# A change to a kernel

A Trainium2 kernel in Tile. Each change is traced through the code before it is run; then its result is given, and at the end why.

## The inputs

From the reference program:

~~~python
D_MODEL = 1024
BATCH = 1
SEQ = 256
DEPTH = 2
DEEPNORM_ALPHA = (2 * DEPTH) ** 0.25
DEEPNORM_BETA = (8 * DEPTH) ** -0.25
LN_EPS = 1e-5
RMS_EPS = 1e-6
NUM_BUCKETS = 32
REL_MAX_DIST = 2048
REL_HEADS = 4
GDN_HEADS = 6
GDN_DK = 128
GDN_DV = 128
GDN_CONV = 4
GDN_CHUNK = 64
GDN_QK = GDN_HEADS * GDN_DK
GDN_V = GDN_HEADS * GDN_DV
SWA_CONFIGS = ((128, 1), (512, 4), (2048, 16))
SWA_GROUPS = len(SWA_CONFIGS)
SWA_HEADS = 4
SWA_HEAD_DIM = 64
SWA_BLOCK = 128
SWA_QKV = SWA_GROUPS * SWA_HEADS * SWA_HEAD_DIM
SWA_OUT = SWA_HEADS * SWA_HEAD_DIM
DIFF_HEADS = 4
DIFF_HEAD_DIM = 64
DIFF_QK = DIFF_HEADS * 2 * DIFF_HEAD_DIM
DIFF_V = DIFF_HEADS * 2 * DIFF_HEAD_DIM
Q_BLOCK = 128
GLA_HEADS = 4
GLA_DK = 64
GLA_DV = 128
GLA_GATE_RANK = 16
GLA_GATE_TAU = 16.0
GLA_CHUNK = 64
GLA_QK = GLA_HEADS * GLA_DK
GLA_V = GLA_HEADS * GLA_DV
D_FF = 2816
FFN_CONV = 3
EVEN_SIZES = (GDN_QK, GDN_QK, GDN_V, GDN_V, GDN_HEADS, GDN_HEADS, SWA_QKV, SWA_QKV, SWA_QKV)
N_MIXERS = 2
def setup_inputs(seed=0):
    out = dict(first_inputs(seed))
    for name, value in second_inputs(seed + 1).items():
        if name != "x":
            out[name + "_2"] = value
    return out
def setup_inputs(seed=0):
    import zlib
    import numpy as np
    out = dict(_drawn_inputs(seed))
    spreads = {}
    factors = {'gdn_norm_w': 3.852,
     'diff_lambda': 3.701,
     'diff_norm_w': 2.851,
     'gla_b_gate': 3.303,
     'gla_norm_w': 3.129,
     'ffn_conv_b': 2.767,
     'ret_gn_g_2': 8.0,
     'router_b_2': 4.097}
    for name, (base, spread) in spreads.items():
        noise = np.random.default_rng([zlib.crc32(name.encode()), seed]).standard_normal(out[name].shape)
        drawn = base * np.exp(spread * noise) if base else spread * noise
        out[name] = jnp.asarray(drawn.astype(out[name].dtype))
    for name, factor in factors.items():
        out[name] = (out[name] * factor).astype(out[name].dtype)
    return out
~~~

## The kernel

This version passes the check below. Parts that the changes do not touch are left out, as marked.

~~~python
import math
from contextlib import ExitStack, contextmanager
from itertools import zip_longest
import numpy as np
import concourse.bass as bass
import concourse.tile as tile
from concourse import mybir
F32 = mybir.dt.float32
F32R = mybir.dt.float32r
I32 = mybir.dt.int32
BF16 = mybir.dt.bfloat16
U8 = mybir.dt.uint8
AF = mybir.ActivationFunctionType
ALU = mybir.AluOpType
AX = mybir.AxisListType
PSUM = bass.MemoryType.PSUM
DRAM = bass.MemoryType.DRAM
P = 128
S = 256
NT = S // P
D = 1024
KD = D // P
D_FF = 2816
NFF = D_FF // P
LN_EPS = 1e-5
RMS_EPS = 1e-6
ALPHA = 4.0 ** 0.25
BIG = 1e30
GDN_H = 6
SWA_H = 4
# ... lines 31 to 36 stand in the diff
LAM_INIT = 0.8 - 0.6 * math.exp(-0.3 * 1)
def _consts():
    f = np.float32
    k = np.arange(P)[:, None]
    i = np.arange(P)[None, :]
    parts = {}
    parts["U"] = (k <= i)
    parts["U16"] = (k <= i) / 16.0
# ... lines 45 to 53 left out
    for g, m in enumerate((
# ... lines 55 to 62 left out
    parts["iota64"] = np.broadcast_to(np.arange(64, dtype=f)[None, :], (P, 64))
# ... lines 64 to 70 left out
    off, cols, pos = {}, [], 0
    for n, a in parts.items():
        a = np.asarray(a, f)
        off[n] = (pos, a.shape[1])
        pos += a.shape[1]
        cols.append(a)
# ... lines 77 to 90 left out
    return cf, off, np.ascontiguousarray(ci).view(np.int32), np.ascontiguousarray(oh)
CF, CFO, CI, OH = _consts()
class Chain:
    def __init__(self, gen, slot, ready=None, done=None):
        self.gen, self.slot, self.ready, self.done = gen, slot, ready, done
class Net:
    AHEAD_L = 5
    AHEAD_S = 2
    def __init__(self, ctx, tc, T, log=None):
        self.ctx, self.tc, self.nc, self.T = ctx, tc, tc.nc, T
        nc = self.nc
        e = ctx.enter_context
# ... lines 103 to 109 stand in the diff
        self.act = e(tc.tile_pool(name="act", bufs=1))
        self.sm = e(tc.tile_pool(name="sm", bufs=4))
        self.pmm = e(tc.tile_pool(name="pmm", bufs=3, space=PSUM))
        self.dram = e(tc.tile_pool(name="dram", bufs=1, space=DRAM))
        self.wq = self.wr = self.lnlast = None
        self.n = 0
        self.flip = 0
        self.defers = []
        self.flags = set()
        self.mhalf = self.const.tile([P, 8], F32, name="mhalf")
        nc.gpsimd.memset(self.mhalf, -0.5)
        self.ones = self.const.tile([P, P], F32, name="ones")
        nc.vector.memset(self.ones, 1.0)
        self.ident = self.const.tile([P, P], F32, name="ident")
        nc.gpsimd.memset(self.ident, 0.0)
        nc.gpsimd.affine_select(
            self.ident, self.ident, pattern=[[-1, P]], compare_op=ALU.not_equal,
            fill=1.0, base=0, channel_multiplier=1,
        )
    @contextmanager
    def segment(self, ny):
        with self.tc.tile_pool(name=self.nm("hl"), bufs=3) as self.hl, \
                self.tc.tile_pool(name=self.nm("yp"), bufs=ny) as self.yp, \
                self.tc.tile_pool(name=self.nm("lp"), bufs=1) as self.lp, ExitStack() as self.xps:
            self.xp = self.xps.enter_context(self.tc.tile_pool(name=self.nm("xp"), bufs=1))
            yield
            if self.rec:
                self.ends.append(len(self.splits))
    def nm(self, s):
        self.n += 1
        return f"{s}_{self.n}"
    def defer(self, fn, ticks=1):
        self.defers.append([ticks, fn])
    def tick(self):
        run = []
        for d in self.defers:
            d[0] -= 1
            if d[0] < 0:
                run.append(d)
# ... lines 149 to 151 left out
    def flush(self):
        while self.defers:
            self.tick()
    def drive(self, filler=None, chains=(), per=1):
        pend, active = list(chains), []
        alive = filler is not None
        def fill(n):
            nonlocal alive
            for _ in range(n):
# ... lines 161 to 168 left out
        while True:
            busy = {c.slot for c in active}
# ... lines 171 to 209 left out
    def bank(self):
        return self.pmm.tile([P, 512], F32, tag="mm", name=self.nm("ps"))
    def psum_phase(self, **tags):
        assert sum(tags.values()) <= 5
        self.pcn = tags
        return self.tc.tile_pool(name=self.nm("pph"), bufs=1, space=PSUM)
    def cb(self, tag):
        return self.pc.tile([P, 512], F32, tag=tag, bufs=self.pcn[tag], name=self.nm("pc"))
    def copy(self, out, in_):
        self.flip ^= 1
        if self.flip:
            self.nc.scalar.activation(out, in_, AF.Copy)
        else:
            self.nc.vector.tensor_copy(out, in_)
    def hilo(self, hi, lo, src):
        self.nc.scalar.activation(hi, src, AF.Copy)
        self.nc.vector.tensor_tensor(lo, src, hi.bitcast(F32), op=ALU.subtract)
    def rsqrt(self, out, v, n):
        self.nc.gpsimd.tensor_tensor(out, v, self.mhalf[:, :n], op=ALU.pow)
    def lnset(self, name="natural_log_exp_and_others"):
        self.tc.keep_in_program_order(self.nc.scalar.preload_act_table_set(name))
    @contextmanager
    def ordered(self, *engines):
# ... lines 233 to 235 left out
        last = {}
        for i in list(bb[n:]):
            if i.engine in engines:
                if i.engine in last:
                    self.tc.add_manual_dep(
                        i, last[i.engine],
                        mybir.DependencyInfo(mybir.DependencyClass.NoSync, mybir.DependencyReason.DATA),
                        reason="ordered")
                last[i.engine] = i.name
    def bcast_row(self, pool, src_row, n, tag):
        nc = self.nc
        t = pool.tile([P, n], F32, tag=tag, name=self.nm("bc"), bufs=1)
        r = self.lp.tile([P, D], F32, tag="row", bufs=1, name=self.nm("row"))
# ... lines 249 to 251 left out
    def cols(self, pool, src, n, m, tag):
        r = self.lp.tile([P, D], F32, tag="row", bufs=1, name=self.nm("cr"))[:, : m * P]
        r = r.rearrange("p (m c) -> p m c", m=m)
        for a, b, sr in src:
            self.nc.gpsimd.dma_start(r[:n, a:b, :], sr)
        return self.cols_of(pool, r, n, m, tag)
    def cols_of(self, pool, r, n, m, tag):
        ps = self.bank()
        o = pool.tile([P, m, n], F32, tag=tag, name=self.nm("cc"), bufs=1)
        for j in range(m):
            self.nc.tensor.transpose(ps[:, j * n : j * n + n], r[:n, j, :], self.ident[:n, :n])
        self.nc.vector.tensor_copy(o.rearrange("p m n -> p (m n)"), ps[:, : m * n])
        return o
    def bcast_dma(self, out, src, q):
        q.dma_start(out, bass.AP(tensor=src.tensor, offset=src.offset, ap=[[0, P], [1, out.shape[1]]]))
    def wload(self, src, shape, ring="w"):
# ... lines 268 to 274 stand in the diff
            self._loads_to(i + self.AHEAD_L)
# ... lines 276 to 283 stand in the diff
            t = pool.tile([P, 2048], F32, tag="w", name=self.nm("w"))
# ... lines 285 to 291 stand in the diff
        return self.ltile[i]
    def wsplit(self, i, cut=lambda v: v):
        j = self.si
        self.si += 1
        if self.rec:
            self.splits.append((i, cut))
        self._splits_to(j if self.rec else j + self.AHEAD_S, j)
        return self.stile.pop(j)
    def _splits_to(self, last, j):
        if not self.rec:
            last = min(last, next(e for e in self.ends if e > j) - 1)
        while self.snext <= last:
            i, cut = self.splits[self.snext]
            self._loads_to(i)
            v = cut(self.ltile[i])
            a, n = v.shape[1], int(np.prod(v.shape[1:]))
            h = self.hl.tile([P, 1024], F32R, tag="wh", name=self.nm("wh"))[:, :n]
            l = self.hl.tile([P, 1024], F32R, tag="wl", name=self.nm("wl"))[:, :n]
            if len(v.shape) == 4:
                s = lambda u: u.rearrange("p (a c b) -> p a c b", a=a, c=v.shape[2])
# ... lines 312 to 314 left out
            if len(v.shape) == 3:
                self.hilo(h, l, v)
            self.stile[self.snext] = (h, l)
# ... lines 318 to 324 left out
    def mm3(self, ps, lh, ll, rh, rl, first, last):
        mm = self.nc.tensor.matmul
        mm(ps, lh, rh, start=first, stop=False)
        mm(ps, lh, rl, start=False, stop=False)
        mm(ps, ll, rh, start=False, stop=last)
    def newxT(self):
        xh = self.xp.tile([P, KD, S], F32R, tag="xh", name=self.nm("xh"))
        xl = self.xp.tile([P, KD, S], F32R, tag="xl", name=self.nm("xl"))
        return xh, xl
    def build_xT(self, xn, cols=None, fill=None):
        nc = self.nc
        xh, xl = self.newxT()
        with self.tc.tile_pool(name=self.nm("bx"), bufs=2) as bp:
            for t in range(NT):
                if fill is not None:
                    self.drive(fill[t])
                for b in range(0, KD, 4):
                    ps = self.bank()
                    for j in range(4):
                        nc.tensor.transpose(ps[:, j * P : j * P + P],
                                            xn[:, t, (b + j) * P : (b + j + 1) * P], self.ident)
                    v = lambda u: u[:, b : b + 4, t * P : t * P + P]
                    lo = nc.vector
                    src = ps.rearrange("p (j c) -> p j c", j=4)
                    if cols is not None:
                        s_ = bp.tile([P, 4, P], F32, tag="bx", name=self.nm("bx"))
                        for j in range(4):
                            self.affine(s_[:, j, :], src[:, j, :], cols, b + j, j % 2)
                        src = s_
# ... lines 354 to 370 left out
        ps = self.bank()[:, :S]
        wh, wl = self.wsplit(piece, cut)
        ps = ps[: wh.shape[2]]
# ... lines 374 to 379 left out
    def projN(self, piece, c, x, post, first=False):
# ... lines 381 to 388 left out
        for k0, t in order:
# ... lines 390 to 414 left out
    def outproj(self, wd, ys, acc, n):
        last = []
# ... lines 417 to 442 left out
    def outproj_ln(self, wd, ys, x, gate=None):
        if gate is not None:
            self.xps.close()
            self.wqs = ExitStack()
            self.wq = self.wqs.enter_context(self.tc.tile_pool(
                name=self.nm("wq"), bufs=NQ, side=bass.opposite_side(self.tc.default_side)))
        with self.tc.tile_pool(name=self.nm("op"), bufs=1) as op, self.psum_phase(acc=4, x=1) as self.pc:
            if gate is not None:
                gate = self.ada_gate(op, gate)
            acc = self.newacc()
# ... lines 453 to 459 left out
        T, q = self.T, self.nc.gpsimd
# ... lines 461 to 467 left out
        ps = self.bank()
# ... lines 469 to 482 left out
    def ln_cols(self, s, i, j, ada=None):
        tt = self.nc.vector.tensor_tensor
# ... lines 485 to 487 left out
        sc, sh = self.adac[:, ada, 8:16], self.adac[:, ada, :8]
# ... lines 489 to 493 left out
    def ln_fix(self, rows, x, s, i, j, c=0, n=D):
        nc = self.nc
        x = x[:, :, c : c + n]
        for m, op in ((0, ALU.mult), (1, ALU.add)):
            src = self.T[("ln_g", "ln_b")[m] + ("", "_2")[s]][i, j : j + 1, c : c + n]
# ... lines 499 to 504 left out
    def ln_sums(self, tmp, x, acc, gate, paced, away):
        nc = self.nc
        V = nc.vector
# ... lines 508 to 522 left out
        def end(t):
# ... lines 524 to 551 left out
    def ln(self, tmp, x, acc, gate=None, end=None, paced=True):
# ... lines 553 to 560 left out
        if end is not None:
            (g, b), out = end
            V, G = nc.vector, nc.gpsimd
            for t, h in ((0, 1), (0, 0), (1, 0), (1, 1)):
                sl = slice(h * 512, h * 512 + 512)
# ... lines 566 to 591 left out
    def silu2(self, out, y, tmp):
        self.nc.scalar.activation(tmp, y, AF.Tanh, scale=0.5)
        self.nc.vector.scalar_tensor_tensor(out, tmp, 1.0, y, op0=ALU.add, op1=ALU.mult)
    def ffn(self, layer, xn, x):
        nc, T = self.nc, self.T
# ... lines 597 to 599 left out
        with self.tc.tile_pool(name=self.nm("ffn"), bufs=2) as fp, self.psum_phase(acc=4, x=1) as self.pc:
            acc = self.newacc()
# ... lines 602 to 604 left out
            cw = fp.tile([P, 4, n2], F32, name="ffcw", bufs=1)
            nc.vector.tensor_copy(cw[:, :, :NFF], ct[:, :, :NFF])
            nc.vector.tensor_scalar(cw[:, :, NFF:], ct[:, :, NFF:], 0.5, None, op0=ALU.mult)
            def unit(f, ws):
                o = (f % 2) * P
                ys = [fp.tile([P, S], F32, tag=f"ffy{s}", name=self.nm("ffy")) for s in range(2)]
# ... lines 611 to 623 left out
            def work():
                pend = []
                for f in range(NFF):
                    if f % 2 == 0:
                        ws = [self.wload(wup[:, :, s, f * P : f * P + 2 * P], [P, KD, 2 * P]) for s in range(2)]
                        wd = self.wload(wdn[:, f : f + 2, :], [P, 2, D])
# ... lines 630 to 639 left out
        nc, T = self.nc, self.T
        rel = self.rel = self.fst.tile([P, SWA_H, 256], F32, name="relT")
        tmp = pool.tile([P, 6, P], F32, tag="spT", name=self.nm("relA"), bufs=1).rearrange("p a b -> p (a b)")
        oh, line = tmp[:32, :384], tmp[:SWA_H, 384:]
# ... lines 644 to 652 left out
        ps = self.bank()
# ... lines 654 to 672 left out
        nc.vector.tensor_reduce(m, sc, axis=AX.X, op=ALU.max, negate=True)
# ... lines 674 to 685 left out
    def even_mixer(self, xn, n_ada=0):
        nc, T, tc = self.nc, self.T, self.tc
# ... lines 688 to 691 left out
        with tc.tile_pool(name="em", bufs=2) as gp, self.psum_phase(c0=2, c1=2, x=1) as self.pc:
# ... lines 693 to 847 left out
        nc, T = self.nc, self.T
# ... lines 849 to 858 left out
        ps = self.bank()
# ... lines 860 to 877 left out
        for _ in range(12):
            yield
        ps = self.bank()
# ... lines 881 to 899 left out
        tt, stt, ts = nc.vector.tensor_tensor, nc.vector.scalar_tensor_tensor, nc.vector.tensor_scalar
        mm = nc.tensor.matmul
        c = gs["c"]
        self.flags.add(("go", h))
        bank = lambda: self.cb(f"c{h % 2}")
        if h % 2 == 0:
            gs["on", h] = (gp.tile([P, NT, 2 * P], F32, tag="gon", name=self.nm("gon")),
                           self.sm.tile([P, NT, 2], F32, tag="goss", name=self.nm("goss")))
        on, ss = gs["on", h - h % 2]
# ... lines 909 to 969 left out
        ps = bank()
# ... lines 971 to 998 left out
        pd = bank()
# ... lines 1000 to 1008 left out
        pd = bank()
# ... lines 1010 to 1015 left out
        po = bank()
# ... lines 1017 to 1043 left out
    def odd_mixer(self, x, xn, n_ada=0):
        nc, T, tc = self.nc, self.T, self.tc
        win = T["w_in_odd"][0].rearrange("(k p) c -> p k c", p=P)
        fl = self.flags
        tt, stt = nc.vector.tensor_tensor, nc.vector.scalar_tensor_tensor
        mm = nc.tensor.matmul
        act = nc.scalar.activation
        with tc.tile_pool(name="om", bufs=2) as op, self.psum_phase(d0=1, d1=1, g=3) as self.pc:
# ... lines 1052 to 1295 left out
        for _ in range(min(n, len(self.adaq))):
# ... lines 1297 to 1327 left out
    def sb_attention(self, x, xn):
        nc, T, tc = self.nc, self.T, self.tc
        win = T["sb_w_in_2"][0].rearrange("(k p) c -> p k c", p=P)
        fl = self.flags
        mm, act = nc.tensor.matmul, nc.scalar.activation
        tt, stt = nc.vector.tensor_tensor, nc.vector.scalar_tensor_tensor
        ys = [None] * 8
        with tc.tile_pool(name="sb", bufs=2) as sp, self.psum_phase(z0=2, z1=2, o=1) as self.pc:
            one = lambda shape, nm: sp.tile(shape, F32, name=nm, bufs=1)
# ... lines 1337 to 1363 left out
            def pair(b):
                zs = [self.cb(f"z{b % 2}") for _ in range(2)]
                for kt in range(2):
                    for e in range(2):
                        sl = slice(e * 64, e * 64 + 64)
# ... lines 1369 to 1393 left out
                po = self.cb("o")
# ... lines 1395 to 1411 left out
    def rot_tables(self, pool):
        nc, T = self.nc, self.T
        ts, stt, act = nc.vector.tensor_scalar, nc.vector.scalar_tensor_tensor, nc.scalar.activation
# ... lines 1415 to 1419 left out
        src = T["positions_2"]
# ... lines 1421 to 1424 left out
        ts(ang, ang, fr, None, op0=ALU.mult)
# ... lines 1426 to 1434 left out
        for nmt, sh in (("rotc", 0.25), ("rots", 0.0)):
# ... lines 1436 to 1446 left out
    def retention(self, x, xn):
        nc, T, tc = self.nc, self.T, self.tc
        win = T["ret_w_in_2"][0].rearrange("(k p) c -> p k c", p=P)
        fl = self.flags
        mm, tt, ts = nc.tensor.matmul, nc.vector.tensor_tensor, nc.vector.tensor_scalar
        ys = [None] * 16
        with tc.tile_pool(name="rt", bufs=2) as rp, self.psum_phase(r=2, o=3) as self.pc:
# ... lines 1454 to 1492 left out
            def pair(hp):
                q, k, v = st[hp, 0], st[hp, 1], st["v", hp]
                pss = [self.cb("r") for _ in range(2)]
                for kt in range(2):
                    for a in range(2):
                        for e in range(2):
                            sl = slice(e * 64, e * 64 + 64)
# ... lines 1500 to 1510 left out
                for e in range(2):
                    po = self.cb("o")
# ... lines 1513 to 1527 left out
                for e in range(2):
                    while ("rg", hp, e) not in fl:
                        yield
                    for t in range(NT):
                        i = 2 * e + t
                        sl = slice(e * 256, e * 256 + 256)
# ... lines 1534 to 1555 left out
    def router(self, mp, hT):
        nc, T = self.nc, self.T
        tt, stt, ts = nc.vector.tensor_tensor, nc.vector.scalar_tensor_tensor, nc.vector.tensor_scalar
        red = nc.vector.tensor_reduce
        mm = nc.tensor.matmul
        E = N_EXP
        new = lambda n, *s: mp.tile([P, NT, *s], F32, tag="r_" + n, name=self.nm("r" + n), bufs=1)
        rw, rb, cst = self.moe_c
        ps = self.bank()
# ... lines 1565 to 1569 left out
        ps = self.bank()
# ... lines 1571 to 1575 left out
        l4, G = lg.rearrange("p t (g c) -> p (t g) c", c=4), NT * 4
        g4 = lambda v: v.rearrange("p (t g) -> p t g", t=NT)
        one = lambda v: v[:, :, None].to_broadcast([P, G, 4])
# ... lines 1579 to 1581 left out
        mx, pr, sm = new("mx", 1), new("pr", E + 8), new("sm", 1)
# ... lines 1583 to 1587 left out
        red(mx, g4(v1), axis=AX.X, op=ALU.max)
        tt(v2, v2, lx, op=ALU.max)
# ... lines 1590 to 1593 left out
        w2, w1 = tile("w2", G), tile("w1", G)
        tt(w2, v2, v1, op=ALU.subtract)
        nc.scalar.activation(w2, w2, AF.Exp)
        rk = cst["rk4"]
        def first(oh, v, m, r, n):
            b4 = lambda u: u[:, :, None].to_broadcast([P, n, 4])
            tt(oh, v, b4(m), op=ALU.is_ge)
            yield
            tt(oh, oh, rk[:, None, :].to_broadcast([P, n, 4]), op=ALU.mult)
            yield
            red(r, oh, axis=AX.X, op=ALU.max)
# ... lines 1605 to 1607 left out
        def groups():
            red(sm, pr[:, :, :E], axis=AX.X, op=ALU.add)
# ... lines 1610 to 1612 left out
            tt(pr[:, :, E:], pr[:, :, E:], bc(sm, 8), op=ALU.mult)
            yield
            tt(gs, pr[:, :, E : E + 4], pr[:, :, E + 4 :], op=ALU.add)
            yield
            red(gm, gs, axis=AX.X, op=ALU.max)
            yield
            yield from first(og, gs, gm, tile("gr", NT), NT)
        def members():
            yield from first(o1, l4, v1, tile("r1", G), G)
            stt(l4, o1, -BIG * 100.0, l4, op0=ALU.mult, op1=ALU.add)
            yield
            yield from first(o2, l4, v2, tile("r2", G), G)
            tt(sel, o1, o2, op=ALU.add)
            yield
        def weights():
            ts(w1, w2, 1.0, None, op0=ALU.add)
# ... lines 1629 to 1634 left out
        o1, o2, sel = tile("o1", G, 4), tile("o2", G, 4), tile("sel", G, 4)
        comb = new("comb", E)
        for _ in zip_longest(members(), groups(), weights()):
            pass
        ob = one(og.rearrange("p t g -> p (t g)"))
        s16 = lambda v: v.rearrange("p (t g) c -> p t (g c)", t=NT)
        c4 = comb.rearrange("p t (g c) -> p (t g) c", c=4)
        sb = tile("sb", NT, E, dt=BF16)
        tt(sb.rearrange("p t (g c) -> p (t g) c", c=4), sel, ob, op=ALU.mult)
        tt(sel, sel, ob, op=ALU.mult)
        tt(o1, o1, one(w1), op=ALU.mult)
        tt(o2, o2, one(w2), op=ALU.mult)
        tt(o1, o1, o2, op=ALU.add)
        tt(c4, o1, ob, op=ALU.mult)
        ps = self.bank()
        mm(ps[:, : 2 * E], cst["Lst16"], sb.rearrange("p t e -> p (t e)"), start=True, stop=False)
        mm(ps[:, E : 2 * E], cst["ones16"], sb[:, 0, :], start=False, stop=True)
        for t in range(NT):
            mm(ps[:, 2 * E : 3 * E], cst["ones16"], sb[:, t, :], start=t == 0, stop=t == 1)
# ... lines 1654 to 1669 stand in the diff
        nc.gpsimd.memset(rw, 0.0)
        nc.gpsimd.dma_start(rw[:, :, :N_EXP], T["router_w_2"].rearrange("(k p) e -> p k e", p=P))
        rb = pool.tile([P, N_EXP], F32, name="rbias")
        src = T["router_b_2"]
        nc.gpsimd.dma_start(rb, bass.AP(tensor=src.tensor, offset=src.offset, ap=[[0, P], [1, N_EXP]]))
        cst = self.cload(pool, "iota64", "rk16", "rk4", "sel16")
        cst.update(self.cload(pool, "Lst"))
        for n, v in (("Lst", cst["Lst"]), ("ones", self.ones)):
            cst[n + "16"] = pool.tile([P, P], BF16, name=n + "16")
            nc.gpsimd.tensor_copy(cst[n + "16"], v)
        self.moe_c = rw, rb, cst
    def moe(self, layer, xn, out=None):
        nc, T, tc = self.nc, self.T, self.tc
        tt, stt, ts = nc.vector.tensor_tensor, nc.vector.scalar_tensor_tensor, nc.vector.tensor_scalar
        mm = nc.tensor.matmul
        ia = 2 * layer + 1
# ... lines 1686 to 1713 stand in the diff
                for b in range(0, KD, 4):
                    ps = self.bank()
                    for j in range(4):
                        nc.tensor.transpose(ps[:, j * P : j * P + P], xn[:, t, (b + j) * P : (b + j + 1) * P],
# ... lines 1718 to 1739 stand in the diff
                            mm(ps[:, k * P : k * P + P], xn[:, t, (4 * a + k) * P : (4 * a + k + 1) * P],
                               pef[:, t, :], start=t == 0, stop=t == 1)
# ... lines 1742 to 1881 stand in the diff
    pass
def network(tc, T, log):
    with ExitStack() as ctx:
        net = Net(ctx, tc, T, log)
        nc = net.nc
        x = net.newx()
        net.lnset("exp_and_others")
        for t in range(NT):
            nc.sync.dma_start(x[:, t, :], T["x"][0][t * P : t * P + P, :])
        with net.segment(8), tc.tile_pool(name="fst", bufs=1) as net.fst:
            ada2 = lambda: [net.ada(n) for n in N_ADA[2:4]]
            for layer in range(2):
                if layer == 0:
                    ys = net.even_mixer(x, N_ADA[0])
                    net.outproj_ln(T["w_out_even"][0], ys, x)
                else:
                    ys = net.odd_mixer(xT, x, N_ADA[1])
                    net.outproj_ln(T["w_out_odd"][0], ys, x)
                xT = net.build_xT(x, net.ln_cols(0, layer, 0), ada2())
                net.ffn(layer, x, xT)
                if layer == 0:
                    xT = net.build_xT(x, net.ln_cols(0, layer, 1), ada2())
        mc = ctx.enter_context(tc.tile_pool(name="mc", bufs=1))
        net.moe_consts(mc)
        with net.segment(8):
            net.drive(net.ada(48))
            xT = net.build_xT(x, net.ln_cols(0, 1, 1, 0))
            ys = net.sb_attention(xT, x)
            net.outproj_ln(T["sb_w_out_2"][0], ys, x, 0)
        net.moe(0, x)
        with net.segment(16):
            xT = net.build_xT(x, net.ln_cols(1, 0, 1, 2))
            ys = net.retention(xT, x)
            net.outproj_ln(T["ret_w_out_2"][0], ys, x, 2)
        net.moe(1, x, T["out"][0].rearrange("(t p) d -> p t d", p=P))
        if net.rec:
            raise _Recorded((net.loads, net.splits, net.ends))
_CONSTS = {"cf": CF, "ci": CI, "oh": OH}
def kernel(**inputs):
# ... lines 1921 to 1923 left out
    def build(log):
        nc = bacc.Bacc("TRN2", target_bir_lowering=False, num_devices=1)
        T = {
            n: nc.dram_tensor(f"in_{n}_dram", a.shape, mybir.dt.from_np(a.dtype), kind="ExternalInput").ap()
            for n, a in arrays.items()
        }
        T["out"] = nc.dram_tensor("out_0_dram", (1, S, D), F32, kind="ExternalOutput").ap()
# ... lines 1931 to 1940 left out
~~~

## The check

Each version is built for the chip and then run in the instruction-level simulator with its race detector on. The run must end, and the outputs must be finite and agree with the reference within bounds. A version can fail by a data race, a semaphore race, a deadlock, NaN or inf, wrong values, a read of memory that it has not written, or a refusal by the build. The simulator fills memory that was never written with NaN and refuses most reads of bytes that still belong to an earlier tile. Tile gives a tile its slot at its first write; tiles of one tag take their slots in the order in which the code first writes them, while other ready work may be reordered; a deadlock over slots is found when the kernel is built.

## Change 1, to the kernel above

~~~diff
--- before.py
+++ after.py
@@ -31,6 +31,7 @@
 GRP = 3
 RET_H = 8
 N_EXP = 16
+NX = 7
 NW, NQ, NR = 6, 8, 4
 N_ADA = (18, 17, 3, 0)
 TP_MID, TP_LO = 0.0019350051879882812, 3.01991598195675e-07
@@ -103,7 +104,7 @@
         self.rec = log is None
         self.loads, self.splits, self.ends = ([], [], []) if log is None else log
         self.li = self.si = self.lnext = self.snext = 0
-        self.ltile, self.stile = {}, {}
+        self.ltile, self.stile, self.dyn = {}, {}, {}
         self.byname = {a.tensor.name: a.tensor for a in T.values()}
         self.const = e(tc.tile_pool(name="const", bufs=1))
         self.wp = e(tc.tile_pool(name="wp", bufs=NW))
@@ -268,7 +269,8 @@
         i = self.li
         self.li += 1
         if self.rec:
-            self.loads.append((src.tensor.name, src.offset, [list(a) for a in src.ap], shape, ring))
+            at = src if isinstance(src, tuple) else (src.tensor.name, src.offset, [list(a) for a in src.ap])
+            self.loads.append((at, shape, ring))
         if self.rec:
             self._loads_to(i)
         else:
@@ -276,8 +278,10 @@
         return i
     def _loads_to(self, i):
         while self.lnext <= min(i, len(self.loads) - 1):
-            name, off, ap, shape, ring = self.loads[self.lnext]
+            src, shape, ring = self.loads[self.lnext]
             if ring == "wq" and self.wq is None or ring == "wr" and self.wr is None:
+                break
+            if src[0] == "dynamic" and src not in self.dyn:
                 break
             n = int(np.prod(shape[1:]))
             pool = {"w": self.wp, "wq": self.wq, "wr": self.wr}[ring]
@@ -285,7 +289,11 @@
             v = t[:, :n]
             if len(shape) == 3:
                 v = v.rearrange("p (a b) -> p a b", a=shape[1])
-            self.nc.sync.dma_start(v, bass.AP(tensor=self.byname[name], offset=off, ap=ap))
+            if src[0] == "dynamic":
+                src = self.dyn[src]()
+            else:
+                src = bass.AP(tensor=self.byname[src[0]], offset=src[1], ap=src[2])
+            self.nc.sync.dma_start(v, src)
             self.ltile[self.lnext] = v
             self.lnext += 1
     def wtile(self, i):
@@ -1654,16 +1662,47 @@
         slot = new("slot", E)
         stt(slot, ps[:, : 2 * E].rearrange("p (t e) -> p t e", t=NT), 1000.0, s16(sel), op0=ALU.add, op1=ALU.mult)
         ts(slot, slot, -1000.0, None, op0=ALU.add)
-        cnt = mp.tile([P, 8], F32, name=self.nm("cnt"), bufs=1, tag="r_cnt")
-        ex8 = mp.tile([P, 3, 8], F32, name=self.nm("ex8"), bufs=1, tag="r_ex8")
-        exi = mp.tile([P, 8], I32, name=self.nm("exi"), bufs=1, tag="r_exi")
-        red(cnt, ps[:, 2 * E : 3 * E].rearrange("p (a b) -> p a b", b=2), axis=AX.X, op=ALU.max)
-        for r in range(3):
-            ts(ex8[:, r, :], cnt, 64.0 * (r + 1), None, op0=ALU.is_gt)
-        tt(ex8[:, 0, :], ex8[:, 0, :], ex8[:, 1, :], op=ALU.add)
-        tt(ex8[:, 0, :], ex8[:, 0, :], ex8[:, 2, :], op=ALU.add)
-        nc.vector.tensor_copy(exi, ex8[:, 0, :])
-        return slot, comb, exi
+        cnt = mp.tile([P, E], F32, name=self.nm("cnt"), bufs=1, tag="r_cnt")
+        nc.vector.tensor_copy(cnt, ps[:, 2 * E : 3 * E])
+        return slot, comb, cnt
+    def extra_units(self, mp, cnt):
+        nc = self.nc
+        E = N_EXP
+        G = nc.vector
+        tt, ts = G.tensor_tensor, G.tensor_scalar
+        io = self.moe_c[2]["iota64"]
+        tile = lambda n, *s, dt=F32: mp.tile([P, *s], dt, tag="u_" + n, name=self.nm("u" + n), bufs=1)
+        x, y, one = tile("x", E), tile("y", E), tile("one", E)
+        ts(x, cnt, 64.0, None, op0=ALU.is_gt)
+        for r in (2, 3):
+            ts(y, cnt, 64.0 * r, None, op0=ALU.is_gt)
+            tt(x, x, y, op=ALU.add)
+        c = [tile("c0", E), tile("c1", E)]
+        G.tensor_copy(c[0], x)
+        s = 1
+        while s < E:
+            G.tensor_copy(c[1][:, :s], c[0][:, :s])
+            tt(c[1][:, s:], c[0][:, s:], c[0][:, : E - s], op=ALU.add)
+            c.reverse()
+            s *= 2
+        c = c[0]
+        b = lambda v: v[:, None, :].to_broadcast([P, NX, E])
+        iu = io[:, :NX, None].to_broadcast([P, NX, E])
+        m, w = tile("m", NX, E), tile("w", NX, E)
+        tt(m, b(c), iu, op=ALU.is_gt)
+        tt(x, c, x, op=ALU.subtract)
+        tt(w, b(x), iu, op=ALU.is_le)
+        tt(m, m, w, op=ALU.mult)
+        off, ex, exi = tile("off", NX), tile("ex", NX + 1), tile("exi", NX + 1, dt=I32)
+        tt(w, m, b(x), op=ALU.mult)
+        nc.vector.tensor_reduce(off, w, axis=AX.X, op=ALU.add)
+        tt(off, off, io[:, :NX], op=ALU.subtract)
+        ts(off, off, 64.0, -64.0, op0=ALU.mult, op1=ALU.add)
+        tt(w, m, b(io[:, :E]), op=ALU.mult)
+        nc.vector.tensor_reduce(ex[:, :NX], w, axis=AX.X, op=ALU.add)
+        G.tensor_copy(ex[:, NX:], c[:, E - 1 :])
+        G.tensor_copy(exi, ex)
+        return m, off, exi
     def moe_consts(self, pool):
         T, nc = self.T, self.nc
         rw = pool.tile([P, KD, 32], F32, name="rw")
@@ -1686,28 +1725,36 @@
         scale, shift = self.adac[:, ia, 8:16], self.adac[:, ia, :8]
         cols = self.ln_cols(1, layer, 0, ia)
         cst = self.moe_c[2]
-        wg = T["moe_w_gate_2"][layer].rearrange("e (k p) f -> e p k f", p=P)
-        wu = T["moe_w_up_2"][layer].rearrange("e (k p) f -> e p k f", p=P)
-        wd = T["moe_w_down_2"][layer].rearrange("e (k p) d -> e p k d", p=P)
+        dram = [T[f"moe_w_{n}_2"][layer] for n in ("gate", "up", "down")]
+        wg, wu, wd = (w.rearrange("e (k p) f -> e p k f", p=P) for w in dram)
         NP = N_EXP // 2
         with self.wqs, tc.tile_pool(name=self.nm("wr"), bufs=NR) as self.wr, \
                 tc.tile_pool(name=self.nm("moe"), bufs=1) as mp, \
                 self.psum_phase(acc=4, x=1) as self.pc:
             pieces, nload, NB = {}, 0, NQ + NW + NR
+            def part(u, m, a):
+                d, n = dram[m], (512, 512, 256)[m]
+                v = d[bass.ds(unit_at(u), 1), a * n : a * n + n, :]
+                return v.rearrange("o (k p) f -> p (o k) f", p=P)
+            def ask(pr, m, e, a):
+                nonlocal nload
+                step, w = (4, 4, 2)[m], (wg, wu, wd)[m]
+                if pr < NP:
+                    src = w[2 * pr + e][:, a * step : a * step + step, :]
+                else:
+                    src = ("dynamic", layer, m, a)
+                    self.dyn[src] = lambda: part(0, m, a)
+                i = self.wload(src, [P, step, w.shape[3]],
+                               ring=("wq" if nload % NB < NQ else "w" if nload % NB < NQ + NW else "wr"))
+                pieces.setdefault((pr, m), []).append(i)
+                nload += 1
             order = [(0, 0)]
             for pr in range(NP):
                 order += [(pr, 1), *([(pr + 1, 0)] if pr < NP - 1 else []), (pr, 2)]
             for pr, m in order:
-                step, w = (4, 4, 2)[m], (wg, wu, wd)[m]
                 for a in range(2):
                     for e in range(2):
-                        i = self.wload(w[2 * pr + e][:, a * step : a * step + step, :], [P, step, w.shape[3]],
-                                       ring=("wq" if nload % NB < NQ else "w" if nload % NB < NQ + NW else "wr"))
-                        pieces.setdefault((pr, m), []).append(i)
-                        nload += 1
-            end = pieces[NP - 1, 2][-1]
-            self._loads_to(pieces[0, 0][0] + NB - 1)
-            follow = lambda pr, m: self._loads_to(min(pieces[pr, m][-1] + NB, end + NW - 1))
+                        ask(pr, m, e, a)
             big = lambda tag, shape, dt=F32, bufs=1: mp.tile(shape, dt, tag=tag, name=self.nm(tag), bufs=bufs)
             hT = big("y", [P, KD, S])
             for t in range(NT):
@@ -1718,22 +1765,25 @@
                                             self.ident)
                     for j in range(4):
                         self.affine(hT[:, b + j, t * P : t * P + P], ps[:, j * P : j * P + P], cols, b + j, j % 2)
-            slot, comb, exi = self.router(mp, hT)
+            slot, comb, cnt = self.router(mp, hT)
             io = cst["iota64"]
             acc = self.newacc()
-            vals = [nc.values_load(exi[:1, pr : pr + 1], min_val=0, max_val=3) for pr in range(NP)]
+            extra = {}
+            def unit_at(u):
+                if u not in extra:
+                    extra[u] = nc.values_load(extra["exi"][:1, u : u + 1], engines=[mybir.EngineType.SP],
+                                              min_val=0, max_val=N_EXP - 1)
+                return extra[u]
             fin = list(cols)
-            def gather(pr, xs=None, pt=None, cw=None, r=None):
-                so = slot[:, :, 2 * pr : 2 * pr + 2]
-                if r is not None:
-                    s0, so = so, big("so", [P, NT, 2])
-                    ts(so, s0, -64.0 * (r + 1), None, op0=ALU.add)
+            def gather(so, cb, bufs=2):
+                xs, pt = big("xs", [P, KD, P], bufs=bufs), big("pt", [P, S], F32R, bufs=3)
+                cw = big("cw", [P, 1], bufs=2)
                 pe = big("pe", [P, NT, 2, 64])
                 for t in range(NT):
                     tt(pe[:, t], io[:, None, :].to_broadcast([P, 2, 64]),
                        so[:, t, :, None].to_broadcast([P, 2, 64]), op=ALU.is_equal)
                 pef = pe.rearrange("p t e s -> p t (e s)")
-                for a in range(2 if xs is not None else 0):
+                for a in range(2):
                     ps = self.bank()
                     for k in range(4):
                         for t in range(NT):
@@ -1742,140 +1792,168 @@
                     for k in range(4):
                         self.affine(xs[:, 4 * a + k, :], ps[:, k * P : k * P + P],
                                     fin, 4 * a + k, k % 2)
-                if pt is None:
-                    return
                 ps = self.bank()
+                n = cb.shape[2]
                 for t in range(NT):
-                    mm(ps[:, 256:272], pef[:, t, :], comb[:, t, :], start=t == 0, stop=t == 1)
+                    mm(ps[:, 256 : 256 + n], pef[:, t, :], cb[:, t, :], start=t == 0, stop=t == 1)
                 for t in range(NT):
                     nc.tensor.transpose(ps[:, t * P : t * P + P], pef[:, t, :], self.ident)
                 for e in range(2):
                     sl = slice(64 * e, 64 * e + 64)
-                    ts(cw[sl], ps[sl, 256 + 2 * pr + e : 257 + 2 * pr + e], 0.5, None, op0=ALU.mult)
+                    ts(cw[sl], ps[sl, 256 + e : 257 + e], 0.5, None, op0=ALU.mult)
                 self.copy(pt, ps[:, :S])
-            def up(pr, m, xs, ps, k0=0, k1=KD):
-                wt = [self.wtile(i) for i in pieces[pr, m]]
-                for k in range(k0, k1):
-                    for e in range(2):
-                        mm(ps[64 * e : 64 * e + 64, :], xs[:, k, 64 * e : 64 * e + 64],
-                           wt[2 * (k // 4) + e][:, k % 4, :], start=k == 0, stop=k == KD - 1)
-                return ps
-            def flip(h, hT):
-                ps = self.bank()
-                for f in range(4):
-                    nc.tensor.transpose(ps[:, f * P : f * P + P], h[:, f * P : f * P + P], self.ident)
-                self.copy(hT, ps)
-            def down(pr, hT, hf, ps):
-                wt = [self.wtile(i) for i in pieces[pr, 2]]
-                for f in range(4):
-                    for e in range(2):
-                        mm(ps[64 * e : 64 * e + 64, :], hT[:, f * P + 64 * e : f * P + 64 * e + 64],
-                           wt[2 * (f // 2) + e][:, f % 2, hf * 512 : hf * 512 + 512], start=f == 0, stop=f == 3)
-                return ps
+                return xs, pt, cw
             def weigh(y, pd, cw):
                 nc.scalar.activation(y[:, 0, :], pd, AF.Copy, scale=cw)
                 stt(y[:, 1, :], pd, cw, y[:, 0, :].bitcast(F32), op0=ALU.mult, op1=ALU.subtract)
-            def scatter(pt, ys, hfs=(0, 1), first=False, last=False):
-                for t in range(NT):
-                    for hf, y in zip(hfs, ys):
-                        for v in range(2):
-                            i = mm(acc[t][hf], pt[:, t * P : t * P + P], y[:, v, :],
-                                   start=first and v == 0, stop=last and v == 1)
-                            tc.keep_in_program_order(i)
-            extra = {}
-            def extra_gate(pr, r=0):
-                if r == 0:
-                    extra[pr] = (big("ho", [P, 3, 512], bufs=2), big("po", [P, S], F32R, bufs=2),
-                                 big("cwo", [P, 1], bufs=2), big("xo", [P, KD, P]))
-                ho, po, cwo, xo = extra[pr]
-                with tc.If(vals[pr] > r):
-                    if r < 2:
-                        extra_gate(pr, r + 1)
-                    gather(pr, xo, *((po, cwo) if r == 0 else (None, None)), r=r)
-                    self.silu2(ho[:, r, :], up(pr, 0, xo, self.bank()), ho[:, r, :])
-                if r == 0:
-                    follow(pr, 0)
-            def extra_up(pr, r=0):
-                ho, _, _, xo = extra[pr]
-                with tc.If(vals[pr] > r):
-                    if r > 0:
-                        gather(pr, xo, r=r)
-                    tt(ho[:, r, :], ho[:, r, :], up(pr, 1, xo, self.bank()), op=ALU.mult)
-                    flip(ho[:, r, :], ho[:, r, :])
-                    if r < 2:
-                        extra_up(pr, r + 1)
-                if r == 0:
-                    follow(pr, 1)
-            def extra_down(pr, r=0):
-                ho, po, cwo, _ = extra[pr]
-                with tc.If(vals[pr] > r):
-                    if r > 0:
-                        gather(pr, pt=po, cw=cwo, r=r)
+            class Pair:
+                n = 512
+                def __init__(s, pr):
+                    s.pr = pr
+                def wt(s, m):
+                    return [self.wtile(i) for i in pieces[s.pr, m]]
+                def slots(s):
+                    so = slot[:, :, 2 * s.pr : 2 * s.pr + 2]
+                    return gather(so, comb[:, :, 2 * s.pr : 2 * s.pr + 2])
+                def up(s, m, xs, ps):
+                    wt = s.wt(m)
+                    for k in range(KD):
+                        for e in range(2):
+                            mm(ps[64 * e : 64 * e + 64, :], xs[:, k, 64 * e : 64 * e + 64],
+                               wt[2 * (k // 4) + e][:, k % 4, :], start=k == 0, stop=k == KD - 1)
+                    return ps
+                def down(s, hT, cw):
+                    wt = s.wt(2)
+                    y = big("y", [P, 2, 2, 512], F32R)
                     for hf in range(2):
-                        y = big("yx", [P, 2, 512], F32R)
-                        weigh(y, down(pr, ho[:, r, :], hf, self.bank()), cwo)
-                        scatter(po, [y], (hf,))
-                    if r < 2:
-                        extra_down(pr, r + 1)
-                if r == 0:
-                    follow(pr, 2)
-            def slots(pr):
-                xs, pt, cw = big("xs", [P, KD, P], bufs=2), big("pt", [P, S], F32R, bufs=3), big("cw", [P, 1], bufs=2)
-                gather(pr, xs, pt, cw)
-                return xs, pt, cw
-            def gate(pr, xs):
-                ps = up(pr, 0, xs, self.bank() if pr else self.cb("x"))
-                h = big("h", [P, 512])
+                        ps = self.cb("x") if hf == 0 else self.bank()
+                        for f in range(4):
+                            for e in range(2):
+                                mm(ps[64 * e : 64 * e + 64, :], hT[:, f * P + 64 * e : f * P + 64 * e + 64],
+                                   wt[2 * (f // 2) + e][:, f % 2, hf * 512 : hf * 512 + 512],
+                                   start=f == 0, stop=f == 3)
+                        weigh(y[:, hf], ps, cw)
+                    return y
+                def scatter(s, pt, y, first=False):
+                    for t in range(NT):
+                        for hf in range(2):
+                            for v in range(2):
+                                i = mm(acc[t][hf], pt[:, t * P : t * P + P], y[:, hf, v, :],
+                                       start=first and v == 0, stop=False)
+                                tc.keep_in_program_order(i)
+            class Unit(Pair):
+                n = 256
+                def __init__(s, u, wt=None):
+                    s.u = u
+                    s.wt = wt or (lambda m: [self.wtile(i) for i in pieces[NP, m]])
+                def slots(s):
+                    m, off = extra["m"], extra["off"]
+                    w = big("uw", [P, 2, NT, N_EXP])
+                    so, cb = big("uso", [P, NT, 2]), big("ucb", [P, NT, 2])
+                    b = m[:, s.u : s.u + 1, :].to_broadcast([P, NT, N_EXP])
+                    tt(w[:, 0], slot, b, op=ALU.mult)
+                    tt(w[:, 1], comb, b, op=ALU.mult)
+                    for i, o in enumerate((so, cb)):
+                        nc.vector.tensor_reduce(o[:, :, 0], w[:, i], axis=AX.X, op=ALU.add)
+                    ts(so[:, :, 0], so[:, :, 0], off[:, s.u : s.u + 1], None, op0=ALU.add)
+                    for o in (so, cb):
+                        nc.vector.tensor_copy(o[:, :, 1], o[:, :, 0])
+                    return gather(so, cb)
+                def up(s, m, xs, ps):
+                    wt = s.wt(m)
+                    for k in range(KD):
+                        for e in range(2):
+                            mm(ps[64 * e : 64 * e + 64, :256], xs[:, k, 64 * e : 64 * e + 64],
+                               wt[k // 4][:, k % 4, 256 * e : 256 * e + 256], start=k == 0, stop=k == KD - 1)
+                    return ps[:, :256]
+                def down(s, hT, cw):
+                    wt = s.wt(2)
+                    y = big("yu", [P, 2, 512], F32R, bufs=2)
+                    ps = self.cb("x")
+                    for f in range(4):
+                        for e in range(2):
+                            c = (f % 2) * P + 64 * (f // 2)
+                            mm(ps[64 * e : 64 * e + 64, :], hT[:, c : c + 64],
+                               wt[f // 2][:, f % 2, e * 512 : e * 512 + 512], start=f == 0, stop=f == 3)
+                    weigh(y, ps, cw)
+                    return y
+                def scatter(s, pt, y, last=False):
+                    for t in range(NT):
+                        for hf in range(2):
+                            sl = slice(64 * hf, 64 * hf + 64)
+                            for v in range(2):
+                                i = mm(acc[t][hf], pt[sl, t * P : t * P + P], y[sl, v, :],
+                                       start=False, stop=last and v == 1)
+                                tc.keep_in_program_order(i)
+            def gate(it, xs, ps):
+                ps = it.up(0, xs, ps)
+                h = big("h", [P, 512])[:, : it.n]
                 self.silu2(h, ps, h)
                 return h
-            xs, pt, cw = slots(0)
-            h = gate(0, xs)
-            extra_gate(0)
+            def flip(h):
+                n = h.shape[1]
+                ps = self.bank()
+                for f in range(n // P):
+                    nc.tensor.transpose(ps[:, f * P : f * P + P], h[:, f * P : f * P + P], self.ident)
+                hT = big("hT", [P, 512])[:, :n]
+                self.copy(hT, ps[:, :n])
+                return hT
+            def more(u):
+                with tc.If(extra["n"] > u):
+                    wt = {}
+                    for m in range(3):
+                        sh = [P, (4, 4, 2)[m], (512, 512, 1024)[m]]
+                        wt[m] = []
+                        for a in range(2):
+                            t = self.wr.tile([P, 2048], F32, tag="w", name=self.nm("wx"))
+                            v = t.rearrange("p (a b) -> p a b", a=sh[1])
+                            nc.sync.dma_start(v, part(u, m, a))
+                            wt[m].append(v)
+                    it = Unit(u, wt.get)
+                    xs, pt, cw = it.slots()
+                    h = gate(it, xs, self.bank())
+                    tt(h, h, it.up(1, xs, self.bank()), op=ALU.mult)
+                    it.scatter(pt, it.down(flip(h), cw))
+                    if u < NX - 1:
+                        more(u + 1)
+            its = [Pair(pr) for pr in range(NP)] + [Unit(0)]
+            cur = its[0].slots()
+            h = gate(its[0], cur[0], self.cb("x"))
             back = None
-            for pr in range(NP):
-                last = pr == NP - 1
-                ps = up(pr, 1, xs, self.cb("x") if pr else self.bank(), 0, 4)
-                if pr > 0:
-                    extra_down(pr - 1)
-                up(pr, 1, xs, ps, 4)
+            for n, it in enumerate(its):
+                last = n == NP
+                xs, pt, cw = cur
+                ps = it.up(1, xs, self.cb("x") if n else self.bank())
+                if n == NP - 2:
+                    extra["m"], extra["off"], extra["exi"] = self.extra_units(mp, cnt)
+                    for m in range(3):
+                        for a in range(2):
+                            ask(NP, m, 0, a)
                 tt(h, h, ps, op=ALU.mult)
                 if not last:
-                    nxt = slots(pr + 1)
-                if pr == 0:
+                    cur = its[n + 1].slots()
+                if n == 0:
                     for hf in range(2):
                         self.ln_fix(big("yx", [P, 2, 512]), xn, 1, layer, 0, hf * 512, 512)
                     fin[:] = scale, shift
-                if pr > 1:
-                    scatter(*back)
-                extra_up(pr)
-                hT = big("hT", [P, 512])
-                flip(h, hT)
+                if n > 0:
+                    back[0].scatter(*back[1:], **({"first": True} if n == 1 else {}))
+                hT = flip(h)
                 if not last:
-                    h = gate(pr + 1, nxt[0])
+                    h = gate(its[n + 1], cur[0], self.bank())
                 else:
                     tail, grow = (self.wq.tile([P, 2048], F32, tag="w", name=self.nm("tail")) for _ in range(2))
                     tail = tail.rearrange("p (t c) -> p t c", t=NT)
                     self.ada_gate_to(grow, ia)
-                y = big("y", [P, 2, 2, 512], F32R)
-                ys = y[:, 0], y[:, 1]
-                pd = down(pr, hT, 0, self.cb("x"))
-                weigh(ys[0], pd, cw)
-                if not last:
-                    extra_gate(pr + 1)
-                pd = down(pr, hT, 1, self.bank())
-                weigh(ys[1], pd, cw)
-                if pr == 0:
-                    scatter(pt, ys, first=True)
-                back = pt, ys
-                if not last:
-                    xs, pt, cw = nxt
+                back = it, pt, it.down(hT, cw)
             if out is not None:
-                gb = [big("xs", [P, D], bufs=2) for _ in range(2)]
+                gb = [big("gb", [P, D], bufs=2) for _ in range(2)]
                 for m in range(2):
                     nc.sync.dma_start(gb[m][:1], T[("ln_g_2", "ln_b_2")[m]][layer, 1:2, :])
                     nc.gpsimd.partition_broadcast(gb[m], gb[m][:1], channels=P)
-            extra_down(NP - 1)
-            scatter(*back, last=True)
+            extra["n"] = nc.values_load(extra["exi"][:1, NX : NX + 1], min_val=0, max_val=NX)
+            more(1)
+            back[0].scatter(*back[1:], last=True)
             self.ln(tail, xn, acc, grow[:, :D], None if out is None else (gb, out), paced=False)
         self.wq = self.wr = None
 class _Recorded(Exception):
~~~

### Trace

1. Hunks in diff order.
 - `NX = 7`, and `self.dyn` is added.
 - `wload` and `_loads_to` accept a `("dynamic", layer, m, a)` source. They stop there until its key is in `dyn`, then build the AP from a register.
 - `router` returns `cnt` [P,16] instead of `exi`.
 - `extra_units` is new: tags `u_*`, results `m`, `off`, `exi`.
 - `moe` gets `part` and `ask`, and `follow` is gone. `gather` allocates `xs`, `pt`, `cw`. Classes `Pair` and `Unit` and a nested `more` are added. Tags `yu`, `uso`, `ucb`, `uw`, `gb` are new; `ho`, `po`, `cwo`, `xo`, `so` are gone.

2. Is seven units enough? Every token selects two experts, so 512 assignments exist. An expert with extra x has at least 64x+1 of them. Sum x = 8 would need more than 512, so the maximum is 7. One expert has at most 256 tokens, so x is at most 3, and the tests at 64, 128 and 192 suffice. `values_load(... max_val=NX)` holds.

3. Prefix sum: s = 1, 2, 4, 8. Each trip writes `c[1][:, :s]` and `c[1][:, s:]` in full, then reverses, so `c[0]` is inclusive after the last trip. `x = c - x` is exclusive. Example: counts 150 (expert 0) and 70 (expert 3). Then x = 2, 1 and c = 2,2,2,3. Unit 1: `c > 1` and `x <= 1` select only expert 0. off = (0-1)*64-64 = -128, so ranks 128 to 149 map to 0 to 21. Unit 2 has expert 3 with exclusive 2: off = -64. Both are right. `ex` holds the expert number, and column 7 is the total from `c[:, E - 1 :]`.

4. What if no extra exists? `Unit(0)` always runs. m is all 0, off is -64, `so` is -64, and nothing equals iota. `pe`, `pt` and `cw` are zero, the expert number is 0, and the contribution is a finite zero. Unselected tokens have slot -1000 and remain negative.

5. Are all the weights in `ltile` when `wtile` reads them? All 96 static `ask` calls run before the router, and each calls `_loads_to(i)` or beyond. The removed `follow` calls reached at most `end + NW - 1` = end+5, which equals the AHEAD_L reach of the last `wload`. Removing them loses no load. At the last static one, lookahead meets a dynamic key absent from `dyn` and breaks. At n = 6, `extra["exi"]` is assigned first, then six asks set `dyn` before `wload`. Each key includes the layer, so no stale function of layer 0 is used. The first reader is `gate(its[8])` in n = 7, which is later.

6. Rings of those six: nload 96 to 101, mod 18 = 6 to 11. NQ = 8, so 96 and 97 (remainders 6, 7) go to `wq` and 98 to 101 (8 to 11) to `w`. Does `tail`/`grow` in `wq` then starve? wq has 8 slots. Loads 90 to 95 are `(7,1)` halves and `(7,2)`, read in trip 7; 96 and 97 are the gate of Unit 0, also read in trip 7. `grow` is written in trip 8 and `tail` after it, in `self.ln`, so those slots are released by work that does not depend on them. The next segment's lookahead tiles in `w` wait on tiles that trip 8 frees, and trip 8 does not need them.

7. `more` makes six `wr` tiles with NR = 4. Can the fifth block? It needs a gate tile's slot, and the release hangs on `it.up(0)`, which needs only the first two tiles and `xs`. The fifth DMA is written earlier in code but is not ready, and other ready work inside the block may go first. The sixth is the same. The last static `wr` loads, 86 to 89, are read by trip 7, before `more`. No cycle.

8. Unit arithmetic. Both halves of `so` and `cb` are equal, so `xs` columns 0-63 and 64-127 are copies of the same tokens. `up` gives rows 64e the features 256e to 256e+255 in `ps[:, :256]`. `flip` has n = 256 and puts feature 256e+128f at columns 128f+64e. In `down`, f = 3 reads c = 128+64 = 192, which is feature 384, and `wt[1][:, 1]` is rows 384 to 511. Correct. Half e of the output holds model columns 512e; `scatter` uses `y[sl]` for `acc[t][hf]`, and `pt[sl]` is the same one-hot either way. The 0.5 in `cw` matches `silu2`.

9. Do the row tiles in `scatter` share a bank? The Trainium skill's PSUM page says different row tiles writing one bank and quadrant at once collide. hf = 0 uses partitions 0-63 into `acc[t][0]`, and hf = 1 uses 64-127 into `acc[t][1]`. Each bank gets one half row tile only; the Pair matmuls use all rows. Closed by the index `acc[t][hf]`.

10. Accumulation: trip 1 scatters Pair 0 with `first=True`, and each bank has one start at v = 0. Trips 2 to 8 scatter Pairs 1 to 7, `more` adds with `start=False`, and the final Unit has `last=True`. The signatures match: only Pair receives `first`, only Unit `last`. In `gather`, the weight group finishes before the transposes rewrite the bank's bits.

11. Tile lifetimes. `pt` bufs=3: n-1, n and n+1 are live at `slots`. `cw` needs 2, and `xs` has 2. `y` bufs=1: the scatter of n-1 precedes `down` of n; in trip 0 its tenant is `hT` of the router, already read. `hT` and `h` are each consumed before the next write. Tag `x`: `up(1)` is drained by `tt` before `down` takes it. `yu` bufs=2: Unit 0's tile lives through `more`, and each extra unit frees the other slot by its scatter. Slots come from a free pool, so no rotation onto the held one.

12. `fin`: `slots(1)` in trip 0 precedes `ln_fix` and uses `cols`; later gathers use `scale, shift` on the fixed `xn`. Right for both.

13. Space in bytes per partition. Removed: ho 12288, po 2048, xo 4096, small ones about 250, total near 18680. Added: gb 8192 (layer 1), yu 8192, uw 256, m and w 896, others about 550, near 18080. The pool does not grow. PSUM stays 3+4+1 = 8 banks.

14. Operands: `exi` is I32 in SBUF, and indices 0 to 15 fit the bounds. `part` gives [128,4,512] or [128,2,1024], each 2048 elements. The merge `(o k)` has o = 1, so no real stride conflict exists; how the builder merges it is unprinted. Tile `one` is never read. `s.wt = wt or ...` receives the bound `wt.get`, which is true.

15. Forecast: no fault follows from the printed lines. The riskiest new accesses are the register-addressed loads and the six-in-four `wr` use. They are closed by `exi` being written before `ask`, and by `up(0)` needing only the first two tiles. A pass is expected, with residual risk in the builder's treatment of the conditional block.

Verdict before the run: it passes the check (chance of passing: 75 in 100).

### Result

The version deadlocked.

~~~text
DeadlockException: Deadlock detected!
Tile pt_2237_12721 (needed by I-12687, BassTileConditionalBlock from kernel.py::1902) is waiting for a slot of tag 'pt' of pool 'moe_1942' (bufs=3); only 1 of that tag's slots is held (by pt_2205_12519), but this control-flow block can't start until as many are free as its body uses.
Tile w_2409_13744 (needed by I-13745, InstDMACopy from kernel.py::296) is waiting for a slot of tag 'w' of pool 'wp' (bufs=6); all of that tag's slots are held by w_2181_12381, w_2182_12383, w_2183_12385, w_2184_12387, w_2185_12389, w_2402_13657.
If the tiles on a line above must be live at the same time, raise bufs= for their tag or give some of them another tag.
  line 2016, in kernel: nc = build(log)
  line 2009, in build: with tile.TileContext(nc) as tc:
~~~

## Trying a fix

The first line says that the conditional block cannot start: `pt` has 3 slots, `pt_2205_12519` holds one, and the body needs more than the 2 left. The held tile is the one that `Unit(0).slots()` made. It stays live because `back[0].scatter(*back[1:], last=True)` stands after `more(1)`. The body, nested down to `u` = 6, writes six `pt` tiles, evidently counted as all three slots. The block waits for a tile whose last reader follows it. The `wp` line is likely a consequence: prefetched weights wait for work behind the block. The slip repeats in `yu`: two slots, one held by Unit 0, six body tiles. Raising `bufs` could raise the body's count too, and scattering earlier would move the closing `stop`, so the patch gives the body tags that nothing holds across it.

~~~diff
--- before.py
+++ after.py
@@ -1776,6 +1776,6 @@
                 return extra[u]
             fin = list(cols)
-            def gather(so, cb, bufs=2):
-                xs, pt = big("xs", [P, KD, P], bufs=bufs), big("pt", [P, S], F32R, bufs=3)
+            def gather(so, cb, tag="pt", bufs=3):
+                xs, pt = big("xs", [P, KD, P], bufs=2), big(tag, [P, S], F32R, bufs=bufs)
                 cw = big("cw", [P, 1], bufs=2)
                 pe = big("pe", [P, NT, 2, 64])
@@ -1859,5 +1859,5 @@
                     for o in (so, cb):
                         nc.vector.tensor_copy(o[:, :, 1], o[:, :, 0])
-                    return gather(so, cb)
+                    return gather(so, cb, *(("ptx", 1) if s.u else ()))
                 def up(s, m, xs, ps):
                     wt = s.wt(m)
@@ -1869,5 +1869,5 @@
                 def down(s, hT, cw):
                     wt = s.wt(2)
-                    y = big("yu", [P, 2, 512], F32R, bufs=2)
+                    y = big("yx" if s.u else "y", [P, 2, 512], F32R)
                     ps = self.cb("x")
                     for f in range(4):
~~~

Units 1 to 6 use `ptx` and `yx`, and Unit 0 keeps `pt` and takes `y`, which Pair 7's scatter frees before `down`. `yx` was last read by `ln_fix` in trip 0. Nothing held across the block shares a tag with its body: `xs`, `cw`, `h` and `hT` are consumed before it. Space falls by 8192 and rises by 1024 bytes per partition. The residual risk is the block's six `wr` tiles in four slots, and the values, which have not run yet. Chance of passing: 77 in 100.

The patched version passed the check.

The run confirms that the block starts once its body writes `ptx` and `yx`; the `wp` wait is gone too. It does not test the `yu` hunk alone, and nothing ran on a chip. The forecast's "the block's six `wr` tiles" counts one unit: the nest writes 36. The patch cures the fault for the check.

## Why change 1 failed

The rule that decides is in the message: a control-flow block "can't start until as many are free as its body uses". The demand is not the bare count: in the patched version the body still takes six `xs` tiles from `bufs=2`, and the check passes. A demand capped at `bufs` fits both runs. Before the change, `extra_down` kept `back` live across an `If`, but the blocks allocated no `pt`: `po` and `cwo` came from outside.

On a chip. The build stops while the instructions are being ordered, so no program exists and nothing reaches a chip.

The trace in hindsight. Step 11 went wrong. "`pt` bufs=3: n-1, n and n+1 are live" counted only the trips of the loop and left out the six `pt` tiles in `more`. For `yu` it wrote "each extra unit frees the other slot by its scatter", assuming that slots recycle inside the block while Unit 0's tile is held. That tag likely had the same fault, though the message names only `pt` for the block and no run tested `yu` alone.

Step 7 counted six `wr` tiles in `more` where the nest has 36; the message does not name `wr`, and the patched version passed with them unchanged.

The printed code showed `more(u + 1)` inside the `If` and the last scatter after it.

To carry over. When a change puts tile allocations inside a Tile conditional, then for each tag of which the body uses no tile from outside, sum them over all nested levels, cap the sum at `bufs`, and compare it with `bufs` minus the slots whose last use is written after the block and cannot be reordered ahead of it. The cap is inferred from the two runs. Do not count on releases inside the block to lower the number of slots that must be free at its start.
